# A change to a kernel

A Trainium2 kernel in raw Bass. Each change is traced through the code before it is run; then its result is given, and at the end why.

## The inputs

From the reference program:

~~~python
D_MODEL = 1024
BATCH = 1
SEQ = 512
DEPTH = 2
GRID_W = 64
CTX_LEN = 256
N_EVEN = (DEPTH + 1) // 2
N_ODD = DEPTH // 2
NORM_EPS = 1e-6
N_MOD = 6
SSD_WIDTH = D_MODEL
SSD_HEAD_DIM = 64
SSD_HEADS = SSD_WIDTH // SSD_HEAD_DIM
SSD_STATE = 128
SSD_GROUPS = 2
SSD_CONV = 3
SSD_CHUNK = 128
SSD_XBC = SSD_WIDTH + 2 * SSD_GROUPS * SSD_STATE
DT_PROJ_SCALE = 0.1
HY_WIDTH = D_MODEL
HY_SHORT = 3
HY_BANDS = 16
HY_EMB = 1 + 2 * HY_BANDS
HY_FFN = 64
HY_FAST_DECAY = 0.3
HY_SLOW_DECAY = 1.5
HY_DECAY_TARGET = 1e-2
COL_XBC = SSD_WIDTH
COL_DT = COL_XBC + SSD_XBC
COL_HY = COL_DT + 2 * SSD_HEADS
IN_COLS = COL_HY + 3 * HY_WIDTH
MIX_WIDTH = SSD_WIDTH + HY_WIDTH
ATTN_HEAD_DIM = 64
ATTN_Q_HEADS = 16
ATTN_KV_HEADS = 4
ATTN_GROUP = ATTN_Q_HEADS // ATTN_KV_HEADS
ATTN_Q_WIDTH = ATTN_Q_HEADS * ATTN_HEAD_DIM
ATTN_KV_WIDTH = ATTN_KV_HEADS * ATTN_HEAD_DIM
QKV_COLS = ATTN_Q_WIDTH + 2 * ATTN_KV_WIDTH
ATTN_SCALE = ATTN_HEAD_DIM ** -0.5
WINDOW = 128
ATTN_BLOCK = 128
~~~

The reference program's inputs, by name, type and shape:

~~~text
x: float32 [1, 512, 1024]
c: float32 [1, 1024]
ctx: float32 [1, 256, 1024]
c_ctx: float32 [1024]
ada_w: float32 [2, 1024, 6144]
ada_b: float32 [2, 6144]
norm1_g: float32 [2, 1024]
norm2_g: float32 [2, 1024]
hy_in_w: float32 [1, 1024, 5664]
ssd_conv_w: float32 [1, 3, 1536]
ssd_conv_b: float32 [1, 1536]
ssd_dt_bias: float32 [1, 2, 16]
ssd_a_log: float32 [1, 2, 16]
ssd_d: float32 [1, 16]
ssd_norm_g: float32 [1, 1024]
hy_conv_w: float32 [1, 3, 3072]
hy_conv_b: float32 [1, 3072]
hy_w1: float32 [1, 33, 64]
hy_b1: float32 [1, 64]
hy_w2: float32 [1, 64, 64]
hy_b2: float32 [1, 64]
hy_w3: float32 [1, 64, 64]
hy_b3: float32 [1, 64]
hy_w4: float32 [1, 64, 2048]
hy_freq: float32 [1, 3, 64]
hy_bias: float32 [1, 1024]
hy_out_w: float32 [1, 2048, 1024]
attn_qkv_w: float32 [1, 1024, 1536]
attn_sinks: float32 [1, 16]
attn_out_w: float32 [1, 1024, 1024]
ffn_w_in: float32 [2, 1024, 5632]
ffn_w_out: float32 [2, 2816, 1024]
final_g: float32 [1024]
~~~

## The kernel

This version passes the check below. Parts that the changes do not touch are left out, as marked.

~~~python
import concourse.bass as bass
import numpy as np
from concourse import mybir
from contextlib import ExitStack
D = 1024
LAT, CTX = 512, 256
TOK = LAT + CTX
P = 128
KT = D // P
HEADS, HD, GROUPS, STATE = 16, 64, 2, 128
XBC_BLKS = (D + 2 * GROUPS * STATE) // P
HY_FFN, HY_BANDS = 64, 16
# ... lines 13 to 23 left out
STEPS = 2 * TOK // P
# ... lines 25 to 28 left out
SEGS = ((0, LAT), (LAT, TOK))
# ... lines 30 to 38 left out
def weight_jobs():
    jobs, at = [], {}
    def stage(name, items):
        at[name] = len(jobs)
        jobs.extend(items)
    ada0 = [("ada", 0, n) for n in range(24)]
    ada1 = [("ada", 1, n) for n in range(24)]
    stage("ada_a", ada0[:8] + ada1[:8])
    stage("uv", [j for n in range(8) for j in (("uv", 0, n), ada0[8 + 2 * n], ada0[9 + 2 * n])])
    stage("x0", [j for n in range(4) for j in (("x0", 0, n), ada1[8 + 2 * n], ada1[9 + 2 * n])])
    stage("z", [j for n in range(4) for j in (("z", 0, n), ada1[16 + 2 * n], ada1[17 + 2 * n])])
    stage("xbc", [("xbc", 0, n) for n in range(6)])
# ... lines 51 to 57 stand in the diff
            stage(f"down{layer}{half}", [("down", layer, (half, n)) for n in range(8)])
    return jobs, at
JOBS, AT = weight_jobs()
def job_blocks(kind):
    return {"ada": 0, "out0": 1, "down": 1, "v": 0}.get(kind, 2)
def plan():
    used, turn, out, last = [0, 0, 1], 0, [], None
    for kind, layer, _ in JOBS:
# ... lines 66 to 69 left out
        for u in range(n):
            pair = u if n == 2 else turn
            pairs.append((pair, used[pair]))
            used[pair] += 1
# ... lines 74 to 112 left out
def build_kernel(nc, A, out):
# ... lines 114 to 119 left out
    with ctx:
        def sb(name, shape):
            return ctx.enter_context(nc.sbuf_tensor(name, shape, f32))
        def sem(name):
            return ctx.enter_context(nc.semaphore(name))
        x_at = -(-nc.sbuf_base // 32) * 32
        Xt = sb("residual", [P, KT * TOK])
        X = Xt[:, :].rearrange("p (k t) -> p k t", k=KT)
        hn_at = -(-nc.sbuf_base // 32) * 32
        HNt = sb("normed", [P, KT * TOK])
# ... lines 130 to 138 left out
        Tt = sb("temps", [P, 4 * TOK])
# ... lines 140 to 150 left out
        HNH0 = part("normed_first_hi", x_at, 0, KT, TOK)
        YGH = part("mixed_hi", r_at, 0, 2, KT, TOK)
        YGL = [part("ssd_lo", r_at, 18432, KT, TOK), part("hyena_lo", r_at, 12288, KT, TOK)]
        HNH = part("normed_hi", r_at, 16896, KT, TOK)
        HNL = part("normed_lo", hn_at, 0, KT, TOK)
        HIDH = part("hidden_hi", r_at, 0, FH, TOK)
        HIDL = part("hidden_lo", r_at, FH * TOK, FH, TOK)
# ... lines 158 to 163 left out
        OTH = part("attended_hi", hn_at, 0, KT, LAT)
        OTL = part("attended_lo", r_at, 16896, KT, LAT)
        HN = HNt[:, :].rearrange("p (k t) -> p k t", k=KT)
        T = Tt[:, :].rearrange("p (k t) -> p k t", k=4)
# ... lines 168 to 187 left out
        KS = region(0, 2, 6, D)
        UT = region(12288, 6, KT, P)
        G = region(12288, KT, TOK)
# ... lines 191 to 194 left out
        HF = inside(Xt, 0, 3, TOK)
# ... lines 196 to 204 left out
        ZT = inside(Xt, 2560, TOK)
        Z = region(0, KT, TOK)
        XBC = region(18432, XBC_BLKS, TOK)
        XT_ = region(6144, 6, KT, P)
        BT = region(27648, 6, 2, P)
        QT = region(0, KT, LAT)
        KD = region(4096, KV, TOK)
        VT = region(7168, 6, 256)
        RC = region(8704, 2, LAT)
# ... lines 214 to 234 left out
        PS = ctx.enter_context(nc.psum_tensor("psum", [P, 8, 512], f32))
        PSF = PS[:, :, :].rearrange("p b c -> p (b c)")
        def pair(u):
            return PSF[:, 1024 * u:1024 * u + TOK]
        TP = PSF[:, 2048:2048 + TOK]
        NP = PSF[:, 3072:3072 + TOK]
        NS = PS[:, 7, 256:268]
        RS = [T[:, 2, 0:12], T[:, 2, 16:28]]
        MODP = PS[:, 7, 0:192].rearrange("p (l b c) -> p l b c", l=2, b=48)
# ... lines 244 to 250 left out
        blocks_done = sem("blocks_done")
        pair_free = [sem(f"pair_free{u}") for u in range(3)]
# ... lines 253 to 257 left out
        names = """filter_bias filter_mm filter_arg filter_reduced filter_sin
            kg_mm kg_free kg_sd kg_sq kg_ssq kg_root kg_order kd_mm kd_ev bias_in
            sq_ready sq_mm norm_sqrt norm_mul hn_ready conv_first
# ... lines 261 to 264 left out
            q_rot q_done k_done v_done
            at_nsink at_s at_max at_sink at_exp at_pt at_even at_odd at_pv at_rec at_rb at_rbs at_o
            fin_ready out_done eps_ready win2_in bias2_in mask_in
            n_rec n_spread kg_rec kg_spread inv_ready sq_order dta_split wdt_in wdt_hi wdt_lo row_copied flipped sums_ready norm_summed hn_hi hid_hi hid_ready ssq_added mixed_hi mixed_lo at_othi at_otlo"""
        (fb_ready, mlp_mm, mlp_arg, mlp_red, mlp_sin,
         kg_mm, kg_free, kg_sd, kg_sq, kg_ssq, kg_root, kg_ord, kd_mm, kd_ev, bias_in,
         sq_ready, sq_mm, n_sqrt, n_mul, hn_ready, cv_act,
# ... lines 272 to 275 left out
         q_rot, q_done, k_done, v_done,
         at_nsink, at_s, at_max, at_sink, at_exp, at_pt, at_even, at_odd, at_pv, at_rec, at_rb, at_rbs, at_o,
         fin_ready, out_done, eps_ready, win2_in, bias2_in, mask_in,
         n_rec, n_spread, kg_rec, kg_spread, inv_ready, sq_order, dta_split, wdt_in, wdt_hi, wdt_lo, row_copied, flipped, sums_ready, n_summed, hn_hi, hid_hi, hid_ready, ssq_added, mix_hi, mix_lo, at_othi, at_otlo) = (sem(n) for n in names.split())
        def at_row(ap, k):
            return ap[:, bass.ds(k, 1), :].rearrange("p a b -> p (a b)")
        def read(gs, i, b, eng):
            eng.wait_ge(pair_free[PLAN[gs[0]][b][0]], along([PLAN[g][b][1] + 1 for g in gs], i))
        def loops(eng, n, body, chain=None, per=0):
            if n == 0:
                return
            if n == 1:
                body(0)
                return
            if chain is None:
                with eng.Fori(0, n) as i:
                    body(i)
                return
            with eng.Fori(0, n) as i:
# ... lines 295 to 300 stand in the diff
            lo, hi = max(b - 1, 0), min(b + 2, 4)
            return item, g, b, j, e, lo, hi - lo
        def job_turns(eng, name, count, body, chain=None, per=0, peel=0):
            first = AT[name]
            for r in range(peel):
                body([first + r], 0, r)
            full = (count - peel) // SLOTS
# ... lines 308 to 320 left out
        def _(sp):
            def load(gs, i, old):
                s = gs[0] % SLOTS
                for b in range(2):
                    if old == "steps":
                        sp.wait_ge(s_y, 4 * STEPS)
                    if old in ("product", "steps"):
                        sp.wait_ge(blocks_done, along([2 * (g - SLOTS) + 1 + b for g in gs], i))
# ... lines 329 to 332 left out
            def run(first, end, old):
                full = (end - first) // SLOTS
                def turn(i):
                    for r in range(SLOTS):
                        load([first + n * SLOTS + r for n in range(full)], i, old)
                loops(sp, full, turn)
                for g in range(first + full * SLOTS, end):
                    load([g], 0, old)
# ... lines 341 to 345 left out
            for lo, hi in zip(cuts, cuts[1:]):
                run(lo, hi, "" if lo < SLOTS else "steps" if lo == G0 + 1 else "product")
            for half in range(2):
                ks = slice(half * KT // 2, (half + 1) * KT // 2)
                sp.wait_ge(fin_ready, (half + 1) * KT // 2)
                sp.dma_start(out[:, ks, :], HN[:, ks, 0:LAT]).then_inc(out_done, 16)
            sp.wait_ge(out_done, 32)
        @block.tensor
        def _(pe):
# ... lines 355 to 360 left out
            def pair_ready(gs, i, b):
                u = PLAN[gs[0]][b][0]
                if PLAN[gs[0]][b][1] or len(gs) > 1:
                    pe.wait_ge(pair_free[u], along([PLAN[g][b][1] for g in gs], i))
                return u
            def tiles(gs, acc, b, n, rhs, segs, first, last, by_tile=None):
                s = gs[0] % SLOTS
                for k in range(n):
                    if by_tile:
                        by_tile[0](k)
# ... lines 371 to 375 left out
                    if by_tile:
                        by_tile[1](k)
                    for lo, hi in segs:
                        ins = mm(acc[:, lo:hi], WH[:, b, k, :], low[:, lo:hi], start=False, stop=en)
                ins.then_inc(blocks_done, 1)
            def two_blocks(gs, i, rhs, segs=SEGS, between=None, by_tile=None):
                for b in range(2):
                    half_ready(gs, i, b)
                    u = pair_ready(gs, i, b)
                    tiles(gs, pair(u), b, KT, rhs, segs, True, True, by_tile if b == 0 else None)
                    if b == 0 and between:
                        between()
            def one_block(gs, i, rhs, segs=SEGS, by_tile=None):
                u = pair_ready(gs, i, 0)
                n0 = width(gs[0], 0)
                for b in range(2):
                    half_ready(gs, i, b)
                    tiles(gs, pair(u), b, width(gs[0], b), lambda k: rhs(n0 * b + k), segs, b == 0, b == 1,
                          by_tile and [lambda k, wait=wait: wait(n0 * b + k) for wait in by_tile])
            def ada(gs, i):
                for part in range(2):
                    jobs = [g + part for g in gs]
                    s = jobs[0] % SLOTS
                    for b in range(2):
# ... lines 400 to 402 left out
                        for k in range(2):
                            ins = mm(PS[0:2, 6, :], CS[:, 4 * part + 2 * b + k, :],
                                     W[:, s, 8 * b + 4 * k:8 * b + 4 * k + 4, :].rearrange("p a c -> p (a c)"),
                                     start=part == b == k == 0, stop=part == b == k == 1)
                        ins.then_inc(blocks_done, 1)
            def flips(gs, i):
# ... lines 409 to 412 left out
                for q in range(4):
                    col = along([4 * JOBS[g][2] + 2 * q + 96 * JOBS[g][1] for g in gs], i)
                    dst = PS[:, 7, bass.ds(col, 2)] if not isinstance(col, int) else PS[:, 7, col:col + 2]
                    ins = mm(dst, row[0:2, q * P:q * P + P], C[0:2, IDENT, 0:2], start=True, stop=True)
                ins.then_inc(flipped, 1)
            def waits(high, high_base, low, low_base):
                return [lambda k: pe.wait_ge(high, high_base + k + 1), lambda k: pe.wait_ge(low, low_base + k + 1)]
            hn = lambda k: (HNH0[:, k, :], HNL[:, k, :])
            def norm_sums(segs=SEGS):
                for k in range(KT):
                    pe.wait_ge(sq_ready, k + 1)
                    for a, b in segs:
                        ins = mm(NP[:, a:b], C[:, ONES, :], T[:, k % 2, a:b], start=k == 0, stop=k == KT - 1)
                    ins.then_inc(sq_mm, 1)
            def norm_sum(n, segs=SEGS):
                tiles = segs[-1][1] // P
                pe.wait_ge(sums_ready, n + 1)
                for t in range(tiles):
                    ins = mm(NS[:, 2 * t:2 * t + 2], T[:, 3, t * P:t * P + P], C[:, ONES, 0:2],
# ... lines 432 to 449 left out
            for layer in range(3):
                if layer:
                    pe.wait_ge(mlp_sin, layer)
                for a, b in SEGS:
                    if layer == 0:
                        ins = mm(PSF[0:64, a:b], W1S[0:HY_EMB, :], ZT[0:HY_EMB, a:b], start=True, stop=True)
                    else:
                        ins = mm(PSF[0:64, a:b], WS[0:64, layer - 1, :], HF[0:64, layer - 1, a:b],
# ... lines 458 to 462 left out
            for c in range(2):
                for t in range(6):
# ... lines 465 to 469 left out
                    for j in range(2):
                        ins = mm(PS[:, 2 * (n % 2) + j, :], HF[0:64, 2, t * P:t * P + P],
# ... lines 472 to 525 left out
            uv(0, [AT["uv"]], by_tile=waits(hn_hi, 0, hn_ready, 0))
# ... lines 527 to 532 left out
            for c in range(2):
                for f in range(6):
# ... lines 535 to 537 left out
                    if n < 2:
                        pe.wait_ge(pair_free[n % 2], uses(n % 2, AT["x0"]))
                    else:
                        pe.wait_ge(u_prod, n - 1)
                    for j in range(2):
                        tab = C4[:, j, :]
                        for t in ts:
                            o = (t * 512 + f * P) if lat else (2048 + (t - 4) * 256 + (f - 4) * P)
                            ins = mm(PS[:, 2 * (n % 2) + j, :], tab[:, o:o + P],
# ... lines 547 to 550 left out
            for n in range(4):
                g = AT["x0"] + 3 * n
                two_blocks([g], 0, hn, between=lambda: flips([g - 2], 0))
                ada([g + 1], 0)
                pe.wait_ge(p_ready, 12)
                for b in range(2):
# ... lines 557 to 559 left out
                    for f in range(4):
                        for q in range(2):
                            mm(TP[:, 0:LAT], KS[:, q, f, j * P:j * P + P], C4[:, q, f * 512:f * 512 + 512],
                               start=f == 0 and q == 0, stop=f == 3 and q == 1)
                    for f in range(2):
                        for q in range(2):
                            o = 2048 + f * 256
                            ins = mm(TP[:, LAT:TOK], KS[:, q, 4 + f, j * P:j * P + P], C4[:, q, o:o + 256],
                                     start=f == 0 and q == 0, stop=f == 1 and q == 1)
                    ins.then_inc(inv_mm, 1)
            def z_turn(i):
                gs = [AT["z"] + 3 * n for n in range(4)]
                two_blocks(gs, i, hn, between=lambda: flips([g - 2 for g in gs], i))
# ... lines 573 to 576 left out
            for t in range(6):
                acc = PS[:, 4, 32 * t:32 * t + 32]
# ... lines 579 to 593 left out
            for n in range(6):
                two_blocks([AT["xbc"] + n], 0, hn, between=(lambda: flips([AT["xbc"] - 2], 0)) if n == 0 else
# ... lines 596 to 600 left out
                if n == 2:
                    pe.wait_ge(dt_a, 1)
                    for d in range(2):
                        mm(PS[:, 6, 192 * 0 + 96 * d:96 * d + 96].rearrange("p (t h) -> p t h", t=6),
                           C[:, KGTJ if d == 0 else KLTJ, :], DTA[:, :, 16 * d:16 * d + 16], start=True, stop=True)
                    mm(PS[:, 6, 192:384], C[:, ONES, :], DTS[:, 192:384], start=True, stop=True).then_inc(dec_mm, 1)
# ... lines 607 to 610 left out
            for u in range(2):
                pe.wait_ge(pair_free[u], uses(u, AT["out0"]))
# ... lines 613 to 615 left out
            def products_cb(s, d, t):
                pe.wait_ge(s_bst, s + 1)
                at_least(s_cbm, s)
                for g in range(2):
                    ins = mm(PS[:, 5, g * P:g * P + P], BST[d][:, g, :], XBC[:, 10 + g, bass.ds(t * P, P)],
                             start=True, stop=True)
                ins.then_inc(s_cb, 1)
            def segs(s, d, b):
# ... lines 624 to 626 left out
                mm(PS[:, 2 * r, :], SUMS[:, 1 + d, :], AT2H[:, r, :], start=True, stop=False)
                mm(PS[:, 2 * r, :], SUMS[:, 1 + d, :], AT2L[:, r, :], start=False, stop=True)
                mm(PS[:, 2 * r + 1, :], SUMS[:, 0, :], AT2H[:, r, :], start=True, stop=False)
                mm(PS[:, 2 * r + 1, :], SUMS[:, 0, :], AT2L[:, r, :], start=False, stop=True).then_inc(s_seg, 1)
            def heads(s, d, b):
# ... lines 632 to 638 left out
                for h in range(4 * b, 4 * b + 4):
                    hh = h - 4 * b
                    acc = PSF[64 * (h % 2):64 * (h % 2) + 64, 3072 + P * (h // 2):3072 + P * (h // 2) + P]
# ... lines 642 to 645 left out
            def states(s, d, g):
# ... lines 647 to 649 left out
                mm(PS[:, 4, :], BST[d][:, 2 + g, :], XDE[:, 512 * g:512 * g + 512], start=True, stop=True) \
# ... lines 651 to 678 left out
            mixed_waits = waits(mix_hi, 0, mix_lo, 0)
            half_ready([G0], 0, 0)
            first = pair(pair_ready([G0], 0, 0))
            tiles([G0], first, 0, KT, mixed, SEGS, True, False, mixed_waits)
            norm_sums()
            half_ready([G0], 0, 1)
            tiles([G0], first, 1, KT, lambda k: mixed(KT + k), SEGS, False, True,
                  [lambda k, wait=wait: wait(KT + k) for wait in mixed_waits])
            def res_block(name, rhs, segs=SEGS, by_tile=None, skip=0):
                def body(gs, i, r):
                    if isinstance(r, int) and r < skip:
                        return
                    one_block(gs, i, rhs, segs, by_tile if len(gs) == 1 and isinstance(r, int) and r == 0 else None)
                job_turns(pe, name, 8, body, peel=2 if by_tile else 0)
            res_block("out0", mixed, by_tile=mixed_waits, skip=1)
            parts = lambda k: (HNH[:, k, :], HNL[:, k, :])
            def feed_forward(layer, n, segs):
                norm_sum(n, segs)
                for half in range(2):
                    name = f"{layer}{half}"
                    def up(gs, i, r):
                        ready = half == 0 and isinstance(r, int) and r == 0
                        two_blocks(gs, i, parts, segs,
                                   by_tile=waits(hn_hi, KT * n, hn_ready, KT * n) if ready else None)
                    job_turns(pe, "up" + name, FH, up, peel=1)
                    done = FH * (2 * layer + half)
                    res_block("down" + name, lambda k: (HIDH[:, k, :], HIDL[:, k, :]), segs,
                              by_tile=waits(hid_hi, done, hid_ready, done))
# ... lines 707 to 722 stand in the diff
                for k in range(KT):
                    wh = WH[:, k // 4, 2 * (k % 4):2 * (k % 4) + 2, :].rearrange("p a b -> p (a b)")
                    wl = WL[:, g % SLOTS, 2 * k:2 * k + 2, :].rearrange("p a b -> p (a b)")
                    h, l = HNH[:, k, t * P:t * P + P], HNL[:, k, t * P:t * P + P]
                    mm(acc, h, wh, start=k == 0, stop=False)
                    prev = mm(acc, h, wl, start=False, stop=False)
# ... lines 729 to 742 stand in the diff
                    for e in range(2):
                        if c == 0 and p:
                            pe.wait_ge(at_max, 2 * p - 1 + e)
                        rows = slice(64 * e, 64 * e + 64)
                        ins = mm(PSF[:, 1024 * e + at0:1024 * e + at1], QT[rows, 2 * g + j, b * P:b * P + P],
                                 KD[rows, g, key:key + at1 - at0], start=c in (0, 2), stop=c in (len(cuts) - 1, 1))
                        if c == len(cuts) - 1:
                            ins.then_inc(at_s, 1)
            def flip(n):
# ... lines 752 to 755 left out
                for t in range(nl + 2):
                    ins = pe.transpose(PSF[:, 2048 + t * P:2048 + t * P + P],
                                       EX[:, n % 4, 1 + t * P:1 + t * P + P], C[:, IDENT, :])
                ins.then_inc(at_pt, 1)
            def values(item, part):
# ... lines 761 to 767 left out
                for t in range(0, 2) if part == 0 else range(2, nt):
                    kt = lo + t if t < nl else 4 + t - nl
                    for e in range(2):
                        heads_e = PT[item % 2].rearrange("p (j e) c -> p j e c", e=2)[:, :, e, t * P:t * P + P]
                        ins = mm(PS[64 * e:64 * e + 64, 6, 0:256].rearrange("p (j c) -> p j c", j=2),
                                 VT[:, kt, 64 * g:64 * g + 64], heads_e, start=t == 0, stop=t == nt - 1)
                if part:
                    ins.then_inc(at_pv, 1)
            def spread_sums(item):
                pe.wait_ge(at_rec, item + 1)
                if item:
                    pe.wait_ge(at_rbs, item)
                for h in range(4):
                    j, e = divmod(h, 2)
                    ins = mm(PS[64 * e:64 * e + 64, 7, j * P:j * P + P],
                             REC[:, 4 * item + h:4 * item + h + 1].broadcast_to([P, 64]), C[:, IDENT, :],
                             start=True, stop=True)
                ins.then_inc(at_rb, 1)
# ... lines 786 to 791 stand in the diff
                if 0 <= item < 16 and p % 2:
                    values(item, 0)
                item = (p - 4) // 2
                if 0 <= item < 16 and p % 2 == 0:
                    values(item, 1)
                if 1 <= p <= 32:
                    flip(2 * p - 1)
                item = (p - 3) // 2
# ... lines 800 to 802 left out
            for n in range(4):
                two_blocks([AT["out1"] + n], 0, lambda k: (OTH[:, k, :], OTL[:, k, :]), LS)
            feed_forward(1, 3, LS)
            norm_sum(4, LS)
        @block.scalar
        def _(act):
            ch = Count(act, a_ch)
            run = act.activation
# ... lines 811 to 827 left out
            run(CS[:, :, :], V[:, _cols["cc"]:_cols["cc"] + 16].rearrange("p (k c) -> p k c", c=2),
                ACT.Silu).then_inc(silu_c, 1)
            def copy_row(gs, i):
                act.wait_ge(blocks_done, along([2 * g + 4 for g in gs], i))
# ... lines 832 to 834 left out
                run(ROWS[PAIR[gs[-1]] >= 8][0:2, :], PS[0:2, 6, :], ACT.Copy).then_inc(row_copied, 1)
            copy_row([AT["ada_a"]], 0)
            for layer in range(3):
                act.wait_ge(mlp_mm, layer + 1)
                act.wait_ge(fb_ready, 1)
                run(HF[0:64, layer, :], PSF[0:64, 0:TOK], Id, scale=FBV[0:64, layer:layer + 1],
                    bias=FBV[0:64, 6 + layer:7 + layer]).then_inc(mlp_arg, 1)
                act.wait_ge(mlp_red, layer + 1)
                run(HF[0:64, layer, :], HF[0:64, layer, :], ACT.Sin).then_inc(mlp_sin, 1)
                copy_row([AT["ada_a"] + 2 * (layer + 1)], 0)
            early = 4
            for c in range(2):
                for t in range(6):
# ... lines 848 to 851 left out
                    run(SQ2[:, :, :], SD[:, :, t, :], ACT.Square).then_inc(kg_sq, 1)
# ... lines 853 to 859 left out
                run(KR[0], PS[:, 4, 0:16], ACT.Sqrt, scale=0.5, bias=vec("eps", 0)).then_inc(kg_root, 1)
# ... lines 861 to 863 left out
                run(INV[:, :, :], PS[:, 4:6, :], ACT.Copy).then_inc(inv_ready, 1)
# ... lines 865 to 867 left out
            def sqrt_table():
                run(MARK[:, 1:2], vec("eps", 0), ACT.Sqrt)
            def root(segs=SEGS):
                n = 2 * segs[-1][1] // P
                run(RS[0][:, 0:n], NS[:, 0:n], ACT.Sqrt, scale=1.0 / D, bias=vec("eps", 0)).then_inc(n_sqrt, 1)
            def high_parts(muls, segs=SEGS, high=HNH):
                lo, hi = segs[0][0], segs[-1][1]
                for k in range(KT):
                    act.wait_ge(n_mul, muls + k + 1)
                    run(high[:, k, lo:hi], HN[:, k, lo:hi], ACT.Copy).then_inc(hn_hi, 1)
# ... lines 878 to 880 left out
            def conv_first(gs, i, b, wname, bname, blk, tbuf, wait=None):
                act.wait_ge(blocks_done, along([2 * g + 1 + b for g in gs], i))
# ... lines 883 to 886 left out
                run(T[:, tbuf, :], pair(u), Id, scale=blk(wname), bias=blk(bname)).then_inc(cv_act, 1)
# ... lines 888 to 900 left out
            def copy_u(i):
                act.wait_ge(tp_mm, i + 1)
                apart()
                dst = UT[:, :, bass.ds(i, 1) if not isinstance(i, int) else slice(i, i + 1), :]
                run(dst, TP.rearrange("p (t a c) -> p t a c", t=6, a=1), ACT.Copy).then_inc(tp_copied, 1)
# ... lines 906 to 925 left out
            def z_turn(i):
                gs = [AT["z"] + 3 * n for n in range(4)]
                copy_row([g - 2 for g in gs], i)
                for b in range(2):
                    act.wait_ge(blocks_done, along([2 * g + 1 + b for g in gs], i))
                    apart()
                    blk = i * 2 + b
                    dst = Z[:, blk, :] if isinstance(blk, int) else \
                        Z[:, bass.ds(blk, 1), :].rearrange("p a b -> p (a b)")
                    run(dst, pair(b), ACT.Silu).then_inc(pair_free[b], 1)
            loops(act, 4, z_turn)
            def copy_x(blk):
                act.wait_ge(xt_mm, blk + 1)
                if blk < 8:
                    dst = XT_[:, :, blk, :]
                else:
                    dst = BT[:, :, blk - 8, :]
                run(dst, TP.rearrange("p (t c) -> p t c", t=6), ACT.Copy).then_inc(xt_copied, 1)
            def x_by_token(k):
                copy_x(k)
                if k < KT:
                    run(XBC[:, k, :], XBC[:, k, :], ACT.Copy, scale=vec("dskip", k)).then_inc(dx_ready, 1)
            copy_row([AT["xbc"] - 2], 0)
            act.wait_ge(dta_raw, 1)
            run(SPU[:, 1, :], SPU[:, 0, :], ACT.Exp, scale=-1.0).then_inc(sp_exp, 1)
            run(vec("alog", 0, 32), vec("alog", 0, 32), ACT.Exp).then_inc(sp_exp, 1)
            for n in range(6):
# ... lines 953 to 963 left out
                for b in range(2):
                    blk = 2 * n + b
                    read([g], 0, b, act)
                    run(XBC[:, blk, :], T[:, b, :], ACT.Silu).then_inc(xs_ready, 1)
# ... lines 968 to 971 left out
                if n == 3:
                    act.wait_ge(dec_mm, 1)
                    run(DEC, PS[:, 6, 0:384], ACT.Exp).then_inc(dec_ready, 1)
            act.wait_ge(blocks_done, 2 * G0)
            act.dma_start(X[:, :, :], A["xT"]).then_inc(x_in, 16)
            def place_b(s, d, t):
# ... lines 978 to 980 left out
                run(BST[d][:, 0:2, :], XBC[:, 8:10, bass.ds(t * P, P)], ACT.Copy)
                run(BST[d][:, 2:4, :], BT[:, bass.ds(t, 1), :, :].rearrange("p a b c -> p (a b) c"),
                    ACT.Copy).then_inc(s_bst, 1)
            def turn(s0, chunks, last):
                for d in range(2):
                    s = s0 + d
                    for b in range(4):
# ... lines 988 to 993 left out
                        run(LEB[:, r, :], PSF[:, 1024 * r:1024 * r + 1024], ACT.Exp).then_inc(s_exp, 1)
# ... lines 995 to 999 left out
            for k in range(KT):
                run(YGH[:, 1, k, :], G[:, k, :], ACT.Copy).then_inc(mix_hi, 1)
            for k in range(KT):
# ... lines 1003 to 1005 left out
                run(T[:, k % 2, :], XBC[:, k, :], ACT.Square).then_inc(sq_ready, 1)
            act.wait_ge(sq_mm, KT)
            run(T[:, 2, :], NP, ACT.Sqrt, scale=1.0 / D, bias=vec("eps", 0)).then_inc(n_sqrt, 1)
            for k in range(KT):
                act.wait_ge(n_mul, KT + k + 1)
                run(YGH[:, 0, k, :], XBC[:, k, :], ACT.Copy).then_inc(mix_hi, 1)
            def feed_forward(layer, n, segs):
# ... lines 1013 to 1017 left out
                for half in range(2):
                    name = f"up{layer}{half}"
                    done = FH * (2 * layer + half)
                    def up(gs, i, r):
                        act.wait_ge(blocks_done, along([2 * g + 1 for g in gs], i))
                        act.wait_ge(pair_free[1], along([PLAN[g][1][1] for g in gs], i))
                        run(T[:, 0, lo:hi], pair(0)[:, lo:hi], ACT.Silu).then_inc(pair_free[0], 1)
                        read(gs, i, 1, act)
                        apart()
                        run(at_row(HIDH, r)[:, lo:hi], T[:, 1, lo:hi], ACT.Copy).then_inc(hid_hi, 1)
                    job_turns(act, name, FH, up, peel=1)
            feed_forward(0, 1, SEGS)
            sqrt_table()
# ... lines 1031 to 1050 stand in the diff
                act.wait_ge(at_sink, g + 1)
                if n >= 4:
                    act.wait_ge(at_pt, n - 3)
                w = (nl + 2) * P + 1
                run(EX[:, n % 4, 0:w], MS[:, n % 4, 0:w], ACT.Exp, scale=-1.0, bias=NEGM[:, n:n + 1],
                    accum_out=SUMS4[:, n:n + 1]).then_inc(at_exp, 1)
            def keys_even(n):
                item, g, b, j, e, lo, nl = unit(n)
# ... lines 1059 to 1062 left out
                run(PT[item % 2][:, 2 * j, 0:w], PSF[:, 2048:2048 + w], ACT.Copy).then_inc(at_even, 1)
            def sums_copy(item):
# ... lines 1065 to 1067 left out
                run(RBS, PS[:, 7, 0:256], ACT.Copy).then_inc(at_rbs, 1)
            def out_high(item):
                g, b = divmod(item, 4)
                act.wait_ge(at_o, item + 1)
                run(OTH[:, 2 * g:2 * g + 2, b * P:b * P + P], OF.rearrange("p (j c) -> p j c", j=2), ACT.Copy) \
# ... lines 1073 to 1085 left out
            feed_forward(1, 3, (SEGS[0],))
            sqrt_table()
            act.wait_ge(n_summed, 5)
            root((SEGS[0],))
        @block.vector
        def _(dve):
# ... lines 1092 to 1100 left out
            for layer in range(3):
                dve.wait_ge(mlp_arg, layer + 1)
                h, q = HF[0:64, layer, :], T[0:64, 0, :]
# ... lines 1104 to 1115 left out
            def add_squares(x, lo, hi):
                ch.link(TT(T[:, 2, lo:hi], x[:, lo:hi], x[:, lo:hi], ALU.mult))
                return TT(T[:, 3, lo:hi], T[:, 3, lo:hi], T[:, 2, lo:hi], ALU.add)
            hf, hb = Tt[:, 0:512], Tt[:, 512:1024]
            for c in range(2):
                for t in range(6):
# ... lines 1122 to 1127 left out
                    TT(hf, PS[:, 2 * (n % 2), :], WIN[:, t, :], ALU.mult)
                    ins = TT(hb, PS[:, 2 * (n % 2) + 1, :], WIN[:, t, :], ALU.mult)
# ... lines 1130 to 1140 left out
                for f in range(6):
                    inv = INV[:, f >= 4, :]
                    for j in range(2):
                        n = 12 * c + 2 * f + j
                        dst = KS[:, j, f, 512 * c:512 * c + 512]
                        dve.wait_ge(kd_mm, n + 1)
                        ins = TT(dst, PS[:, n % 4, :], inv, ALU.mult)
                        if j == 0:
                            ch.link(ins)
                            ins = TT(dst, dst, BB[:, :], ALU.add)
                        ins.then_inc(kd_ev, 1)
            def norm(n, which=None, layer=0, shift=0, segs=SEGS, last=False):
# ... lines 1153 to 1172 left out
            def next_high(gs, i, b):
                if gs[-1] + 1 < len(JOBS):
                    dve.wait_ge(blocks_done, along([2 * g + 1 + b for g in gs], i))
                    split_high([SPLIT[NTH[g] + 1] for g in gs], i, b)
# ... lines 1177 to 1188 left out
            def conv(gs, i, b, wname, n, blk, count):
                dve.wait_ge(cv_act, count)
                p, t = pair(PLAN[gs[0]][b][0]), T[:, b, :]
                w0, w2 = blk(wname, 0), blk(wname, 2 * n)
                for w, shift in ((w0, -1), (w2, 1)):
                    for j, (lo, hi) in enumerate(SEGS):
# ... lines 1195 to 1198 left out
                ins.then_inc(pair_free[PLAN[gs[0]][b][0]], 1)
            def uv(i):
                gs = [AT["uv"] + 3 * n for n in range(8)]
                for b in range(2):
                    conv(gs, i, b, "hcw", 24, lambda nm, o: dvec(nm, o + 8 + 8 * b, i), i * 2 + (b + 1))
                    next_high(gs, i, b)
# ... lines 1205 to 1208 left out
            for c in range(2):
                for f in range(6):
# ... lines 1211 to 1215 left out
                    uc, us = PS[:, 2 * (n % 2), :], PS[:, 2 * (n % 2) + 1, :]
# ... lines 1217 to 1219 left out
            for n in range(4):
                g = AT["x0"] + 3 * n
                for b in range(2):
                    conv([g], 0, b, "hcw", 24, lambda nm, o: dvec(nm, o, 2 * n + b), 16 + 2 * n + b + 1)
                    next_high([g], 0, b)
                read([g], 0, 1, dve)
# ... lines 1226 to 1231 left out
            def z_turn(i):
                for b in range(2):
                    next_high([AT["z"] + 3 * n for n in range(4)], i, b)
# ... lines 1235 to 1237 left out
            ch.link(TT(raw.rearrange("p (t h) -> p t h", t=6), PS[:, 4, 0:192].rearrange("p (t h) -> p t h", t=6),
# ... lines 1239 to 1258 left out
            gains(1, 0, 4, "n2").then_inc(pair_free[2], 1)
            gains(2, 1, 1, "n1")
            gains(3, 1, 4, "n2").then_inc(gains_ready, 1)
            for n in range(6):
                for b in range(2):
                    if n < 5:
                        next_high([AT["xbc"] + n], 0, b)
                    conv([AT["xbc"] + n], 0, b, "scw", 12, lambda nm, o: dvec(nm, o, 2 * n + b), 24 + 2 * n + b + 1)
            dve.wait_ge(blocks_done, 2 * G0)
# ... lines 1268 to 1287 left out
            def mask_cb(s, d):
# ... lines 1289 to 1291 left out
                TT(CBM[:, d, :, :], PS[:, 5, 0:256].rearrange("p (g c) -> p g c", g=2),
# ... lines 1293 to 1303 left out
            def add_y(s, t, half):
                dve.wait_ge(s_y, s * 4 + (2 * half + 2))
                xs = XBC[:, 4 * half:4 * half + 4, bass.ds(t * P, P)]
                TT(xs, xs, PS[:, 6 + half, :].rearrange("p (k c) -> p k c", k=4), ALU.add).then_inc(s_yadd, 1)
# ... lines 1308 to 1311 left out
            def add_state(s, d, g):
                dve.wait_ge(s_st, s * 2 + (g + 1))
                hg = HST[:, d, 512 * g:512 * g + 512]
                TT(hg, hg, PS[:, 4, :], ALU.add).then_inc(s_stf, 1)
# ... lines 1316 to 1348 left out
            ch.link(dve.reciprocal(T[:, 3, :], T[:, 2, :]))
            for k in range(KT):
                STT(XBC[:, k, :], XBC[:, k, :], vec("sng", k), T[:, 3, :], ALU.mult, ALU.mult).then_inc(n_mul, 1)
# ... lines 1352 to 1354 left out
            def res(name, layer, m, segs, squares=True):
                two = name == "out1"
                lo, hi = segs[0][0], segs[-1][1]
                if squares:
                    ch.link(dve.memset(T[:, 3, lo:hi], 0.0))
                def body(gs, i, r):
                    if not two:
                        next_high(gs, i, 0)
                    for b in range(2 if two else 1):
                        if two or b == 0:
                            next_high(gs, i, b if two else 1)
                        k = r if not two else 2 * r + b
                        if two:
                            dve.wait_ge(blocks_done, along([2 * g + 1 + b for g in gs], i))
                        u = PLAN[gs[0]][b][0]
                        x = at_row(X, k)
                        if gs[-1] + 1 == len(JOBS):
                            dve.wait_ge(blocks_done, 2 * len(JOBS))
                        for j, (a, e) in enumerate(segs):
                            ins = STT(x[:, a:e], pair(u)[:, a:e], column(layer, m, k, j), x[:, a:e],
                                      ALU.mult, ALU.add)
                        ins.then_inc(pair_free[u], 1)
                        if squares:
                            read(gs, i, b, dve)
# ... lines 1379 to 1387 left out
            def feed_forward(layer, n, segs):
                norm(n + 1, 2 * layer + 1, layer, 3, segs)
                lo, hi = segs[0][0], segs[-1][1]
                for half in range(2):
                    name = f"{layer}{half}"
                    done = FH * (2 * layer + half)
                    def up(gs, i, r):
                        next_high(gs, i, 0)
                        next_high(gs, i, 1)
                        read(gs, i, 0, dve)
                        TT(T[:, 1, lo:hi], T[:, 0, lo:hi], pair(1)[:, lo:hi], ALU.mult).then_inc(pair_free[1], 1)
                        dve.wait_ge(hid_hi, r + (done + 1))
                        TT(at_row(HIDL, r)[:, lo:hi], T[:, 1, lo:hi], at_row(HIDH, r)[:, lo:hi].bitcast(f32),
# ... lines 1401 to 1404 left out
            dve.wait_ge(n_mul, 2 * KT)
            dve.wait_ge(x_in, 32)
            res("out0", 0, 2, SEGS)
            feed_forward(0, 1, SEGS)
            norm(3, 2, 1, 0)
            dve.wait_ge(rope_in, 16)
            for m in range(10):
# ... lines 1412 to 1428 stand in the diff
                                     T[64 * g:64 * g + 64, b, :], -1.0, None, ALU.mult)
                    ins.then_inc(k_done, 1)
            dve.wait_ge(v_in, 16)
            TS(NSINK, vec("sink", 0, 16), -1.0, None, ALU.mult).then_inc(at_nsink, 1)
            dve.wait_ge(at_nsink, 1)
            dve.wait_ge(mask_in, 16)
            def row_max(n):
# ... lines 1436 to 1442 left out
                dve.tensor_tensor_reduce(MS[:, n % 4, 1:1 + w], PSF[:, 1024 * e:1024 * e + w], MASK[:, at0:at0 + w],
                                         ATTN_SCALE, NSINK[:, h:h + 1], ALU.add, ALU.min,
                                         NEGM[:, n:n + 1]).then_inc(at_max, 1)
            def keys_odd(n):
# ... lines 1447 to 1451 left out
                dve.tensor_copy(PT[item % 2][:, 2 * j + 1, 0:w], PSF[:, 2048:2048 + w]).then_inc(at_odd, 1)
# ... lines 1453 to 1455 left out
            def outputs(item):
# ... lines 1457 to 1460 left out
                TT(OF, PS[:, 6, 0:256], RBS, ALU.mult).then_inc(at_o, 1)
# ... lines 1462 to 1473 left out
            res("out1", 1, 2, (SEGS[0],))
            feed_forward(1, 3, (SEGS[0],))
            norm(5, segs=(SEGS[0],), last=True)
        @block.gpsimd
        def _(pool):
# ... lines 1479 to 1502 left out
            for k in range(KT):
                dst = T[:, 0 if k else 3, :]
                TT(dst, X[:, k, :], X[:, k, :], ALU.mult).then_inc(sq_order, 1)
                pool.wait_ge(sq_order, max(2 * k, 1))
                if k:
                    TT(T[:, 3, :], T[:, 3, :], T[:, 0, :], ALU.add).then_inc(sq_order, 1)
# ... lines 1509 to 1521 left out
            def low_parts(n, segs=SEGS, high=HNH):
                lo, hi = segs[0][0], segs[-1][1]
                for k in range(KT):
                    pool.wait_ge(hn_hi, KT * n + k + 1)
                    TT(HNL[:, k, lo:hi], HN[:, k, lo:hi], high[:, k, lo:hi].bitcast(f32), ALU.subtract) \
                        .then_inc(hn_ready, 1)
# ... lines 1528 to 1531 left out
            def product(i, first):
                low([AT["uv"] + 3 * (n + 1) for n in ([0] if first else range(8))], i, (0,))
                read([AT["uv"] + 3 * n for n in range(8)], i, 0, pool)
                read([AT["uv"] + 3 * n for n in range(8)], i, 1, pool)
                if not first:
                    pool.wait_ge(tp_mm, i)
                TT(T[:, 2, :], T[:, 0, :], T[:, 1, :], ALU.mult).then_inc(u_ready, 1)
# ... lines 1539 to 1613 left out
            pool.wait_ge(blocks_done, 2 * AT["qkv"])
# ... lines 1615 to 1630 left out
def _constants():
# ... lines 1632 to 1644 left out
    def table(shift):
        parts = []
# ... lines 1647 to 1757 left out
~~~

## The check

Each version is built for the chip and then run in the instruction-level simulator with its race detector on. The run must end, and the outputs must be finite and agree with the reference within bounds. A version can fail by a data race, a semaphore race, a deadlock, NaN or inf, wrong values, a read of memory that it has not written, or a refusal by the build. The simulator fills memory that was never written with NaN and refuses most reads of bytes that still belong to an earlier tile.

## Change 1, to the kernel above

~~~diff
--- before.py
+++ after.py
@@ -51,7 +51,7 @@
     stage("out0", [("out0", 0, n) for n in range(8)])
     for layer in range(2):
         if layer:
-            stage("qkv", [("q", 0, n) for n in range(4)] + [("k", 0, 0), ("v", 0, 0)])
+            stage("qkv", [("k", 0, 0), ("v", 0, 0)] + [("q", 0, n) for n in range(4)])
             stage("out1", [("out1", 0, n) for n in range(4)])
         for half in range(2):
             stage(f"up{layer}{half}", [("up", layer, half * FH + n) for n in range(FH)])
@@ -295,6 +295,8 @@
                 chain.enter(i, per)
                 body(i)
                 chain.leave(n)
+        def rope_job(n):
+            return AT["qkv"] + (0 if n < 2 else 2 + (n - 2) // 2)
         def unit(n):
             item, j, e = n // 4, n % 4 // 2, n % 2
             g, b = divmod(item, 4)
@@ -707,16 +709,14 @@
             feed_forward(0, 1, SEGS)
             norm_sum(2)
             LS = (SEGS[0],)
-            def rotated(b, n):
-                read([AT["qkv"] + n // 2], 0, b, pe)
+            def rotated(n):
+                b = n % 2
+                read([rope_job(n)], 0, b, pe)
                 if n:
                     pe.wait_ge(q_done, n)
                 mm(PS[:, 6, :], C[:, ROT, :], T[:, b, 0:LAT], start=True, stop=True).then_inc(q_rot, 1)
-            for n in range(5):
-                two_blocks([AT["qkv"] + n], 0, parts, LS if n < 4 else SEGS,
-                           between=(lambda: (rotated(0, 2 * n - 2), rotated(1, 2 * n - 1))) if n else None,
-                           by_tile=waits(hn_hi, 2 * KT, hn_ready, 2 * KT) if n == 0 else None)
-            g = AT["qkv"] + 5
+            two_blocks([AT["qkv"]], 0, parts, SEGS, by_tile=waits(hn_hi, 2 * KT, hn_ready, 2 * KT))
+            g = AT["qkv"] + 1
             half_ready([g], 0, 1)
             for t in range(6):
                 acc = PSF[:, 2048 + 256 * t:2048 + 256 * t + 256] if t < 4 else PS[:, 7, 256 * (t - 4):256 * (t - 3)]
@@ -729,14 +729,16 @@
                     ins = mm(acc, l, wh, start=False, stop=k == KT - 1)
             prev.then_inc(blocks_done, 1)
             ins.then_inc(blocks_done, 1)
-            for b in range(2):
-                rotated(b, 8 + b)
+            for n in range(4):
+                two_blocks([AT["qkv"] + 2 + n], 0, parts, LS,
+                           between=lambda: (rotated(2 * n), rotated(2 * n + 1)))
             pe.wait_ge(k_done, 2)
-            pe.wait_ge(v_done, 2)
             for u in range(2):
                 pe.wait_ge(pair_free[u], uses(u, AT["out1"]))
             def score_pair(p):
                 _, g, b, j, _, lo, nl = unit(2 * p)
+                if b == 0:
+                    pe.wait_ge(q_done, 2 + 2 * g + j + 1)
                 w = nl * P
                 cuts = [(0, w, lo * P)] + ([(w, 512, LAT), (512, 640, LAT + P)] if nl == 3 else [(w, 512, LAT)])
                 for c, (at0, at1, key) in enumerate(cuts):
@@ -786,6 +788,10 @@
             for p in range(32 + 5):
                 if p < 32:
                     score_pair(p)
+                if p == 0:
+                    rotated(8)
+                    rotated(9)
+                    pe.wait_ge(v_done, 2)
                 if 1 <= p <= 32:
                     flip(2 * p - 2)
                 item = (p - 3) // 2
@@ -1031,20 +1037,21 @@
             act.wait_ge(n_summed, 3)
             root()
             high_parts(3 * KT)
-            for n in range(5):
-                g = AT["qkv"] + n
-                w = LAT if n < 4 else TOK
-                for b in range(2):
-                    m = 2 * n + b
-                    act.wait_ge(blocks_done, 2 * g + 1 + b)
-                    if m >= 2:
-                        act.wait_ge(q_done, m - 1)
-                    run(T[:, b, 0:w], pair(b)[:, 0:w], ACT.Copy).then_inc(pair_free[b], 1)
-            g = AT["qkv"] + 5
-            act.wait_ge(blocks_done, 2 * g + 2)
-            run(VT[:, 0:4, :], PSF[:, 2048:3072].rearrange("p (t c) -> p t c", t=4), ACT.Copy).then_inc(v_done, 1)
-            act.wait_ge(blocks_done, 2 * g + 2)
-            run(VT[:, 4:6, :], PS[:, 7, :].rearrange("p (t c) -> p t c", t=2), ACT.Copy).then_inc(v_done, 1)
+            for m in range(10):
+                g, b = rope_job(m), m % 2
+                w = LAT if m >= 2 else TOK
+                act.wait_ge(blocks_done, 2 * g + 1 + b)
+                if m >= 2:
+                    act.wait_ge(q_done, m - 1)
+                if m in (2, 3):
+                    act.wait_ge(k_done, m - 1)
+                run(T[:, b, 0:w], pair(b)[:, 0:w], ACT.Copy).then_inc(pair_free[b], 1)
+                if m == 1:
+                    g = AT["qkv"] + 1
+                    act.wait_ge(blocks_done, 2 * g + 2)
+                    run(VT[:, 0:4, :], PSF[:, 2048:3072].rearrange("p (t c) -> p t c", t=4), ACT.Copy) \
+                        .then_inc(v_done, 1)
+                    run(VT[:, 4:6, :], PS[:, 7, :].rearrange("p (t c) -> p t c", t=2), ACT.Copy).then_inc(v_done, 1)
             def probs(n):
                 item, g, b, j, e, lo, nl = unit(n)
                 act.wait_ge(at_max, n + 1)
@@ -1412,17 +1419,17 @@
                 b = m % 2
                 if b == 0:
                     for h in range(2):
-                        next_high([AT["qkv"] + m // 2], 0, h)
-                    if m == 8:
+                        next_high([rope_job(m)], 0, h)
+                    if m == 0:
                         for h in range(2):
-                            next_high([AT["qkv"] + 5], 0, h)
+                            next_high([AT["qkv"] + 1], 0, h)
                 dve.wait_ge(q_rot, m + 1)
                 TT(T[:, 2, 0:LAT], PS[:, 6, :], RC[:, 1, :], ALU.mult)
                 ch.link(TT(T[:, 3, 0:LAT], T[:, b, 0:LAT], RC[:, 0, :], ALU.mult))
-                dst = QT[:, m, :] if m < 8 else T[:, b, 0:LAT]
+                dst = QT[:, m - 2, :] if m >= 2 else T[:, b, 0:LAT]
                 TT(dst, T[:, 3, 0:LAT], T[:, 2, 0:LAT], ALU.add).then_inc(q_done, 1)
                 dve.wait_ge(q_done, m + 1)
-                if m >= 8:
+                if m < 2:
                     for g in range(2):
                         for half in range(2):
                             ins = TS(KD[64 * half:64 * half + 64, 2 * b + g, :],
~~~

### Trace

1. Hunks in order.
   - `weight_jobs`: with A = AT["qkv"], k becomes job A, v A+1, q0..q3 A+2..A+5.
   - `rope_job`: n=0,1 → A; 2,3 → A+2; up to 8,9 → A+5.
   - PE: k goes first over SEGS, then v (banks 4, 5, 7), then the q jobs with `rotated` (bank 6) between blocks. `wait_ge(v_done, 2)` moves and a `q_done` wait joins `score_pair`.
   - PE attention: `rotated(8)`, `rotated(9)` and the v_done wait follow `score_pair(0)`.
   - ACT: copies m=0..9 into T[:, 0/1], new k_done waits at m=2,3, VT copies after m=1.
   - DVE: next_high targets, QT index m-2, KD written at m<2.

2. Plan counts. `job_blocks` gives k and q two blocks on pairs 0 and 1, and v none. The totals at `uses(u, AT["out1"])` do not depend on the order inside the stage. Lines 66 to 69 of `plan` are left out.

3. Can PE start k? `by_tile=waits(hn_hi, 2 * KT, hn_ready, 2 * KT)` sits on block 0, so all eight high and low tiles are present before v or block 1 reads them. The norm covers all of SEGS, so k's extra 256 columns exist.

4. Does v now hit banks still in use? v writes PSF[:, 2048:3072] (banks 4, 5) and bank 7 with no pair_free wait. Pair 2 could hold a last down product, and NS and NP lie in banks 6 and 7. The DVE residual updates and the norm precede n_mul; ACT's `high_parts` waits `n_mul` before `hn_hi`; PE waits hn_hi for all k. Those reads are therefore finished. VT (7168..8704) lies in the old hidden area, whose down readers finished before the same norm.

5. Weight splitting, first trip. DVE m=0 runs `next_high([A])`, waiting blocks_done 2A+1 and 2A+2 and splitting v. It then runs `next_high([A+1])`, waiting 2A+3 and 2A+4 and splitting q0. PE's v needs only the first, and q0 the second. v's `prev.then_inc` comes before the last `mm(acc, l, wh)`, which reads only WH half 1 (k=7, `k // 4`); half 0 may be rewritten after the first increment, and half 1 waits for the second. Nothing in m=0's next_high needs `q_rot`, so v is not blocked.

6. Does the q phase deadlock?
   - PE q0 block 0 waits pair_free[0] for k, from ACT m=0, which needs only 2A+1. `rotated(0)` raises q_rot to 1 and DVE raises q_done to 1. `rotated(1)` needs q_done 1 and ACT's m=1 copy, both reachable. q0 block 1 follows.
   - ACT after m=1 waits for v (2(A+1)+2), which stands before q0 on PE, so VT is copied without any rope result.
   - DVE m=2 waits both q0 blocks and splits q1. Middle trip: `rotated(4)`, `rotated(5)` lie inside q2 and need q_done 4 and 5. DVE m=4 first waits q1's blocks, already complete, then splits q2's successor only after q2: is that circular? `next_high([rope_job(4)])` is next_high([A+3]), that is q1, and splits q2. q2 block 0 follows that split, so there is no cycle.
   - Last: m=8 waits q3's two blocks, with `rotated(6)`, `rotated(7)` served by m=6,7, whose next_high waits only q2. It splits the first out1 job. The chain advances throughout.

7. T[:, b] reuse. ACT m=2 overwrites T[:, 0], which k's KD writes read at full TOK. q_done 1 is raised before those `TS` reads, so q_done alone would not protect them. `if m in (2, 3): act.wait_ge(k_done, m - 1)` gives k_done 1 for m=2 and 2 for m=3, and k_done is attached to the last TS of each m. VectorE's queue is strict FIFO by the Trainium skill, and the earlier TS are in the same stream; the increment sits on the last. For m≥4, q_done m-1 follows the DVE read of m-2, whose PE read preceded q_rot. The copy at m=0 spans 768 columns instead of 512, but the earlier feed-forward users of T are behind the norm chain.

8. Bank 6. `rotated(n)` waits q_done n, after DVE's product of T2 and the sum for n-1. PE then rewrites bank 6 safely. Its old spread contents were read before hn_hi.

9. Score indices. KD uses 2b+g with b = m for m<2, so all four slots are filled by k_done 2, which PE waits for. QT[:, m-2] is complete at q_done m+1. For p=0: 2+0+0+1 = 3, m=2, QT 0. For p=1, j=1: 4. For g=3, j=1: 10, m=9, QT 7. Is the wait needed for b>0? Items run b=0 first within g, so PE has already passed the same value for that g and j.

10. The moved waits. `score_pair(0)` writes columns 0..639 and 1024..1663, banks 0 to 3; `pair_free[u]` at out1's count means ACT has copied q3. `rotated(8)` needs q_done 8, obtainable, since DVE m=7 was released inside q3. v_done 2 then precedes the first `flip` (banks 4, 5), `values` (VT) and `spread_sums` (bank 7), all at p≥1. Could p=1 block before the rope ends? PE has issued `rotated(9)` before `score_pair(1)` waits at_max 1, so DVE can finish m=9 and reach row_max. The p≥1 waits lie after every PE instruction that DVE needs. `values` on bank 6 comes after at_max, hence after m=9's read.

11. Reuse of the normed halves. OTH overlaps HNL and OTL overlaps HNH. The last PE reader is now q3 instead of v. ACT m=9 waits blocks_done 2(A+5)+2 and DVE m=8 waits the same through next_high, so attention output cannot land early. Weight loads follow job numbers through blocks_done.

12. Left out: `split_high`, `half_ready`, Pool's low parts around qkv, the DMA source selection and the placement of EX, PT, MS and MASK. No printed line ties them to the old q-first order.

13. Weighing. No operand form is new and no printed line leaves a read without its writer. The riskiest access is ACT's overwrite of T[:, 0] and T[:, 1] at m=2,3 against the KD reads, closed by the added `act.wait_ge(k_done, m - 1)`. The next is scoring before the rope ends, closed by the `q_done` wait. The forecast is a pass, with residual doubt from unseen Pool and DMA lines.

Verdict before the run: it passes the check (chance of passing: 83 in 100).

### Result

The version passed the check. It also gave the right result on a Trainium2 chip.

## Why change 1 passed

A near version failed with a data race:

~~~text
RaceCondition: Single-core race (core 0)
WRITE(temps) without proper synchronization with prior op READ(temps) which is DVE instruction #885, but this WRITE is only synchronized with DVE instructions through #883.
Prior Instruction I-12524 : DVE TensorScalarPtr out=[dt.float32@phase_set+1871872:[[29184, 64], [1, 768]]] in=[dt.float32@temps_set:[[3072, 64], [1, 768]], -1] op0=AluOpType.mult reverse0=False op1=AluOpType.bypass reverse1=False apply_transpose=False is_tensor_scalar_addr=False is_scalar_tensor_tensor=False is_tensor_tensor_scan=False negate_second_output=False 
[cut]
~~~

From that version to this one:

~~~diff
--- before.py
+++ after.py
@@ -1044,4 +1044,6 @@
                 if m >= 2:
                     act.wait_ge(q_done, m - 1)
+                if m in (2, 3):
+                    act.wait_ge(k_done, m - 1)
                 run(T[:, b, 0:w], pair(b)[:, 0:w], ACT.Copy).then_inc(pair_free[b], 1)
                 if m == 1:
~~~

The riskiest place is ACT's reuse of `T[:, b]`. With k first, DVE raises q_done at `TT(dst, ...)` and only afterwards reads `T[64 * g:64 * g + 64, b, :]` in four `TS` instructions that fill KD. ACT's `act.wait_ge(q_done, m - 1)` at m=2 is met by q_done 1, before those reads. The added `act.wait_ge(k_done, m - 1)` asks for k_done 1 at m=2 and 2 at m=3, and `ins.then_inc(k_done, 1)` sits on the last `TS` of each m.

The near version lacks just these two lines. Its named read, I-12524, writes phase_set at 1871872 = 64 × 29184 + 4096: partition 64, KD slot 0. It reads temps from offset 0, so it is m=0, g=0, half 1. The message says the write is synchronized only through #883, while this read is #885. The write is not named; it is likely ACT's copy at m=2 into `T[:, 0, 0:w]`.

In the old order k held m=8 and 9, so no later turn of that ACT loop overwrote the buffers. The rule comes from the code and the message: a wait covers only what precedes its increment.

The trace in hindsight. The forecast was right. Step 7 decided it: q_done 1 precedes the `TS` reads, and k_done closes the gap; the near run confirms it.

Step 10 is false in "`score_pair(0)` writes columns 0..639 and 1024..1663, banks 0 to 3": unit(0) gives lo 0 and nl 2, so the cuts end at 512 and the columns are 0..511 and 1024..1535, banks 0 and 2. Step 6 is false in "splits q2's successor only after q2": at m=4, `next_high([rope_job(4)])` waits for q1 and splits q2, as its next sentence says. Neither changes the outcome.

Steps 2, 4 and 8 lean partly on left-out lines, and step 12 leaves Pool and `split_high` open; the pass settles those for this run.

To carry over. When a reorder puts a producer with extra late reads of a rotating buffer ahead of further turns, check that the next writer waits on an increment placed after the last of those reads, not on the one that released it before.
